# A change to a kernel

A Trainium2 kernel in raw Bass for eight cores. Each change is traced through the code before it is run; then its result is given, and at the end why.

## The inputs

From the reference program:

~~~python
D_MODEL = 1024
BATCH = 8
SEQ = 4096
DEPTH = 2
HEAD_DIM = 64
ATTN_GROUPS = ((128, 1), (512, 4), (2048, 16))
HEADS_PER_GROUP = 4
N_ATTN_HEADS = HEADS_PER_GROUP * len(ATTN_GROUPS)
ATTN_WIDTH = N_ATTN_HEADS * HEAD_DIM
ATTN_OUT_WIDTH = HEADS_PER_GROUP * HEAD_DIM
ROT_DIM = HEAD_DIM // 4
ROPE_THETA = 500000.0
POOL_WINDOWS = (2, 4, 8, 16)
POOL_WIDTH = D_MODEL // 2
POOL_GROUP = POOL_WIDTH // len(POOL_WINDOWS)
N_BRANCH = 2
IN_WIDTH = 3 * ATTN_WIDTH + POOL_WIDTH + N_BRANCH * D_MODEL
D_FF = (8 * D_MODEL // 3 + 127) // 128 * 128
CONV_WIDTH = 3
PLE_DIM = 256
DN_ALPHA = (2.0 * DEPTH) ** 0.25
DN_BETA = (8.0 * DEPTH) ** -0.25
LN_EPS = 1e-5
NEG_INF = -1e30
def setup_inputs(seed: int = 0) -> dict:
    key = jax.random.key(seed)
    ks = iter(jax.random.split(key, 32))
    def nrm(shape, scale):
        return jax.random.normal(next(ks), shape, jnp.float32) * scale
    return {
        "x": nrm((BATCH, SEQ, D_MODEL), 1.0),
        "p": nrm((DEPTH, BATCH, SEQ, PLE_DIM), 1.0),
        "ln0_g": 1.0 + nrm((D_MODEL,), 0.02),
        "ln0_b": nrm((D_MODEL,), 0.02),
        "w_in": nrm((DEPTH, D_MODEL, IN_WIDTH), D_MODEL ** -0.5),
        "w_attn_out": nrm((DEPTH, ATTN_OUT_WIDTH, D_MODEL), ATTN_OUT_WIDTH ** -0.5),
        "w_pool": nrm((DEPTH, len(POOL_WINDOWS), POOL_GROUP, POOL_GROUP), POOL_GROUP ** -0.5),
        "pool_scale": 1.0 + nrm((DEPTH, POOL_WIDTH), 0.02),
        "w_pool_out": nrm((DEPTH, POOL_WIDTH, D_MODEL), POOL_WIDTH ** -0.5),
        "w_o": nrm((DEPTH, D_MODEL, D_MODEL), DN_BETA * D_MODEL ** -0.5),
        "ln1_g": 1.0 + nrm((DEPTH, D_MODEL), 0.02),
        "ln1_b": nrm((DEPTH, D_MODEL), 0.02),
        "w_up": nrm((DEPTH, D_MODEL, 2 * D_FF), D_MODEL ** -0.5),
        "conv_w": nrm((DEPTH, CONV_WIDTH, 2 * D_FF), CONV_WIDTH ** -0.5),
        "conv_b": nrm((DEPTH, 2 * D_FF), 0.02),
        "w_down": nrm((DEPTH, D_FF, D_MODEL), DN_BETA * D_FF ** -0.5),
        "w_ple": nrm((DEPTH, PLE_DIM, D_MODEL), PLE_DIM ** -0.5),
        "w_ple_gate": nrm((DEPTH, D_MODEL, D_MODEL), D_MODEL ** -0.5),
        "ln2_g": 1.0 + nrm((DEPTH, D_MODEL), 0.02),
        "ln2_b": nrm((DEPTH, D_MODEL), 0.02),
    }
~~~

## The kernel

This version passes the check below. Parts that the changes do not touch are left out, as marked.

~~~python
import math
from contextlib import ExitStack
import numpy as np
import concourse.bass as bass
import concourse.mybir as mybir
from concourse.bass_utils import run_bass_kernel_spmd
F32 = mybir.dt.float32
BF16 = mybir.dt.bfloat16
AF = mybir.ActivationFunctionType
ALU = mybir.AluOpType
S = 4096
D = 1024
KC = 8
TB = 512
NB = S // TB
L = 2
IN_W = 4864
DFF = 2816
NFF = 22
PLE = 256
ALPHA = (2.0 * L) ** 0.25
EPS = 1e-5
DIL = (1, 4, 16)
ROPE_THETA = 500000.0
COMPUTE = ("pe", "act", "dve", "pool")
class _Rec:
    def __getattr__(self, name):
        def f(*a, **k):
            return (name, a, k)
        return f
class Sched:
    NDMA = 24
    def __init__(self, nc, es):
        self.nc = nc
        self.engs = ("pe", "act", "dve", "pool", "sp")
        self.ops = {e: [] for e in self.engs}
        self.cnt = {e: 0 for e in COMPUTE}
        self.sem = {e: es.enter_context(nc.semaphore("c_" + e)) for e in COMPUTE}
        self.nd = {"sp": self.NDMA, "pool": 2, "act": 12}
        self.dsem = {q: [es.enter_context(nc.semaphore("d_%s%d" % (q, i))) for i in range(self.nd[q])]
                     for q in ("sp", "pool", "act")}
        self.ndma = {"sp": 0, "pool": 0, "act": 0}
        self.waited = {e: {} for e in self.engs}
# ... lines 44 to 47 left out
    def _deps(self, eng, reads, writes):
        toks = []
# ... lines 50 to 71 left out
        return list(need.values())
    def _record(self, tok, reads, writes):
        for k in reads:
            lst = self.readers.setdefault(k, [])
# ... lines 76 to 80 left out
    def op(self, eng, fn, reads=(), writes=()):
        waits = self._deps(eng, reads, writes)
        self.cnt[eng] += 1
        tok = (self.sem[eng], self.cnt[eng], eng)
        self.ops[eng].append((waits, fn(_Rec()), self.sem[eng], 1))
        self._record(tok, reads, writes)
    def dma(self, q, out, in_, reads=(), writes=()):
        i = self.ndma[q]
        self.ndma[q] += 1
        sem = self.dsem[q][i % self.nd[q]]
        prev = 16 * (i // self.nd[q])
        val = prev + 16
        waits = self._deps(q, reads, writes)
        if prev > 0 and self.waited[q].get(id(sem), 0) < prev:
            waits.append((sem, prev))
            self.waited[q][id(sem)] = prev
        tok = (sem, val, "dma")
        self.ops[q].append((waits, ("dma_start", (), dict(out=out, in_=in_)), sem, 16))
        self._record(tok, reads, writes)
        self.all_dma_tokens.append(tok)
        return tok
    def barrier(self):
        toks = [(self.sem[e], self.cnt[e], "bar") for e in COMPUTE if self.cnt[e] > 0]
        latest = {}
        pool_sems = set(id(x) for x in self.dsem["pool"])
        for t in self.all_dma_tokens:
            if id(t[0]) in pool_sems:
                continue
            latest[id(t[0])] = t
        toks.extend((t[0], t[1], "bar") for t in latest.values())
        for e in self.engs:
            self.pending[e].extend(toks)
        self.lastw = {k: v for k, v in self.lastw.items() if isinstance(k, tuple) and k[0] == "wb"}
        self.readers = {}
    def final_wait(self, tokens):
        self.pending["sp"].extend(tokens)
        self.ops["sp"].append((self._deps("sp", (), ()), None, None, 0))
    def emit(self, block):
        def runner(e):
            def f(eng):
                for (waits, fn, sem, inc) in self.ops[e]:
                    for (s_, v_) in waits:
                        eng.wait_ge(s_, v_)
                    if fn is not None:
                        getattr(eng, fn[0])(*fn[1], **fn[2]).then_inc(sem, inc)
            return f
# ... lines 127 to 131 left out
WEIGHTS = [
# ... lines 133 to 136 left out
def build_program(n_layers=L, dump=False, stop=None):
    nc = bass.Bass("TRN2", target_bir_lowering=False)
    es = ExitStack()
    with es:
        def din(name, shape, dt=F32):
            return nc.dram_tensor(name, list(shape), dt, kind="ExternalInput").ap()
        xT = din("xT", [D, S])
        pT = din("pT", [L, PLE, S])
        wf = {n: din(n, [L * k * c // 1024, 1024]) for (n, k, c) in WEIGHTS}
        wb = {n: nc.dram_tensor(n + "_b", [L, k, c], BF16, kind="Internal").ap() for (n, k, c) in WEIGHTS}
# ... lines 147 to 155 left out
        yT = nc.dram_tensor("yT", [D, S], F32, kind="ExternalOutput").ap()
        hA = nc.dram_tensor("hA", [D, S], F32, kind="Internal").ap()
        hB = nc.dram_tensor("hB", [D, S], F32, kind="Internal").ap()
        hAb = nc.dram_tensor("hAb", [D, S], BF16, kind="Internal").ap()
        hBb = nc.dram_tensor("hBb", [D, S], BF16, kind="Internal").ap()
        dbg = {}
        if dump:
            for nm in ("d_h0", "d_h1", "d_h2"):
                dbg[nm] = nc.dram_tensor(nm, [D, S], F32, kind="ExternalOutput").ap()
            dbg["d_o"] = nc.dram_tensor("d_o", [128, 2 * S], F32, kind="ExternalOutput").ap()
        def fm(ap):
            return ap.rearrange("(k p) t -> p k t", p=128)
        sc = Sched(nc, es)
        ucount = [0]
        def uname(n):
            ucount[0] += 1
            return "%s_u%d" % (n, ucount[0])
        def sb(name, shape, dt=F32):
            return es.enter_context(nc.sbuf_tensor(name, list(shape), dt))
        ones_f = sb("ones_f", [128, 128])
# ... lines 176 to 181 left out
        lnv = sb("lnv_s", [128, 2 + 4 * L, KC])
        psc = sb("psc_s", [128, L, 4])
        cw = sb("cw_s", [128, L, 4, 2 * NFF])
        icnt = sb("icnt_s", [128, 2, 4, 8])
        banks = [es.enter_context(nc.psum_tensor("bank%d" % i, [128, 512], F32)) for i in range(7)]
        bankT = es.enter_context(nc.psum_tensor("bankT", [128, 1024], BF16))
        B8 = banks + [bankT.bitcast(F32)]
# ... lines 189 to 207 left out
        def issue_late_cast():
            if late_casts:
                a_ = late_casts.pop(0)
                sc.dma("pool", a_[0], a_[1], writes=[a_[2]])
        def issue_early_cast(after):
            if early_casts:
                a_ = early_casts.pop(0)
                sc.dma("pool", a_[0], a_[1], reads=after, writes=[a_[2]])
# ... lines 216 to 223 left out
        sc.op("dve", lambda e: e.tensor_copy(out=mask_b[:].rearrange("p a b -> p (a b)"), in_=mask_f[:]),
              reads=["mask_f"], writes=["mask_b"])
        def ln_acc(r, rkey, kc, tmp, eng="pool"):
            sq, acs, acq = tmp["sq"], tmp["acs"], tmp["acq"]
            j = kc % 2
            if kc == 0:
                sc.op("act", lambda e: e.activation(out=acq[:], in_=r[:, kc, :], func=AF.Square), reads=[(rkey, kc)], writes=["acq"])
                if eng == "pool":
                    sc.op("pool", lambda e: e.tensor_copy(out=acs[:], in_=r[:, kc, :]), reads=[(rkey, kc)], writes=["acs"])
                else:
                    sc.op("act", lambda e: e.activation(out=acs[:], in_=r[:, kc, :], func=AF.Copy), reads=[(rkey, kc)], writes=["acs"])
            else:
                sc.op("act", lambda e: e.activation(out=sq[:, j, :], in_=r[:, kc, :], func=AF.Square), reads=[(rkey, kc)], writes=[("sq", j)])
                sc.op(eng, lambda e: e.tensor_tensor(out=acs[:], in0=acs[:], in1=r[:, kc, :], op=ALU.add), reads=[(rkey, kc), "acs"], writes=["acs"])
                sc.op(eng, lambda e: e.tensor_tensor(out=acq[:], in0=acq[:], in1=sq[:, j, :], op=ALU.add), reads=[("sq", j), "acq"], writes=["acq"])
        def ln_stats(r, rkey, tmp):
            mean, var, acs, acq = tmp["mean"], tmp["var"], tmp["acs"], tmp["acq"]
            b_sum, b_sq = banks[5], banks[6]
# ... lines 242 to 254 left out
            sc.op("dve", lambda e: e.scalar_tensor_tensor(out=mean[:], in0=mean[:], scalar=-1.0, in1=var[:],
                                                          op0=ALU.mult, op1=ALU.mult),
                  reads=["mean", "var"], writes=["mean"])
        def ln_apply_steps(r, rkey, gi, bi, outs, outs_b, tmp, on_done=None, cast_eng="pool"):
            mean, var, yb = tmp["mean"], tmp["var"], tmp.get("yb")
            def chunk(kc):
                kk = (rkey, kc)
                sc.op("dve", lambda e: e.tensor_tensor(out=r[:, kc, :], in0=r[:, kc, :], in1=var[:], op=ALU.mult),
                      reads=[kk, "var"], writes=[kk])
                sc.op("dve", lambda e: e.tensor_tensor(out=r[:, kc, :], in0=r[:, kc, :], in1=mean[:], op=ALU.add),
                      reads=[kk, "mean"], writes=[kk])
                sc.op("act", lambda e: e.activation(out=r[:, kc, :], in_=r[:, kc, :], func=AF.Identity,
                                                    bias=lnv[:, bi, kc:kc + 1], scale=lnv[:, gi, kc:kc + 1]),
                      reads=[kk, "lnv"], writes=[kk])
                if outs_b:
                    if cast_eng == "act":
                        sc.op("act", lambda e: e.activation(out=yb[:, kc, :], in_=r[:, kc, :], func=AF.Copy), reads=[kk], writes=[("yb", kc)])
                    else:
                        sc.op(cast_eng, lambda e: e.tensor_copy(out=yb[:, kc, :], in_=r[:, kc, :]), reads=[kk], writes=[("yb", kc)])
            def fin():
                toks = []
                allk = [(rkey, kc) for kc in range(KC)]
                for (dap, dkey) in outs:
                    toks.append(sc.dma("act", dap, r[:], reads=allk, writes=[dkey]))
                for (dap, dkey) in outs_b:
                    sc.dma("act", dap, yb[:], reads=[("yb", kc) for kc in range(KC)], writes=[dkey])
                if on_done is not None:
                    on_done(toks)
            return [(lambda kc=kc: chunk(kc)) for kc in range(KC)] + [fin]
        final_tokens = []
        with ExitStack() as ph:
            def psb(name, shape, dt=F32):
                return ph.enter_context(nc.sbuf_tensor(uname(name), list(shape), dt))
# ... lines 288 to 301 left out
                for st_ in ln_apply_steps(r, rk, 0, 1, outs, [(fm(hAb)[:, :, bs], ("hAb", b))], tmp,
                                          on_done=(lambda toks: final_tokens.append(toks[-1])) if dump else None, cast_eng="act"):
                    st_()
            sc.barrier()
        for l in range(n_layers):
            g1, b1, g2, b2 = 2 + 4 * l, 3 + 4 * l, 4 + 4 * l, 5 + 4 * l
            lay = ExitStack()
            oT_all = lay.enter_context(nc.sbuf_tensor("oT_all%d" % l, [128, 2, S], BF16))
            with ExitStack() as ph:
                def psb(name, shape, dt=F32):
                    return ph.enter_context(nc.sbuf_tensor(uname(name), list(shape), dt))
                QT = [psb("QT%d" % g, [128, S], BF16) for g in range(3)]
                KT = [psb("KT%d" % g, [128, S], BF16) for g in range(3)]
                VT = [psb("VT%d" % g, [128, S], BF16) for g in range(3)]
# ... lines 316 to 491 left out
            with ExitStack() as ph:
                def psb(name, shape, dt=F32):
                    return ph.enter_context(nc.sbuf_tensor(uname(name), list(shape), dt))
# ... lines 495 to 518 left out
                nring = [0]
                def wload(wname, c0, width=512):
                    s_ = nring[0] % 6
                    nring[0] += 1
                    view = wb[wname][l].rearrange("(k p) n -> p k n", p=128)
                    sc.dma("sp", wr[:, s_, :, 0:width], view[:, :, c0:c0 + width], reads=[("wb", wname, l)], writes=[("wr", s_)])
                    return s_
                def load_block(b):
                    sl = b % 2
                    sc.dma("act", hb2[:, sl], fm(hAb)[:, :, b * TB:(b + 1) * TB], reads=[("hAb", b)], writes=[("hb", sl)])
                    if b > 0:
                        sc.dma("act", hh2[:, sl, :, 0:8], fm(hAb)[:, :, b * TB - 8:b * TB], reads=[("hAb", b - 1)], writes=[("hh0", sl)])
                    else:
                        sc.op("pool", lambda e: e.memset(hh2[:, sl, :, 0:8], 0.0), writes=[("hh0", sl)])
                    if b < NB - 1:
                        sc.dma("act", hh2[:, sl, :, 8:16], fm(hAb)[:, :, (b + 1) * TB:(b + 1) * TB + 8], reads=[("hAb", b + 1)], writes=[("hh1", sl)])
                    else:
                        sc.op("pool", lambda e: e.memset(hh2[:, sl, :, 8:16], 0.0), writes=[("hh1", sl)])
# ... lines 537 to 540 left out
                for b in (range(NB) if runD else ()):
# ... lines 542 to 639 left out
                    for oc in range(KC):
# ... lines 641 to 644 left out
                        for kc in range(KC):
                            sc.op("pe", lambda e, kc=kc, o4=o4, s_o=s_o, bk=bk: e.matmul(bk[:], wr[:, s_o, kc, o4:o4 + 128], mT[:, kc, :],
                                                                                    start=(kc == 0), stop=(kc == KC - 1)),
                                  reads=[("wr", s_o), ("mT", kc)], writes=[bkey])
                        sc.op("dve", lambda e, oc=oc, bk=bk: e.scalar_tensor_tensor(out=r[:, oc, :], in0=hf[:, oc, :], scalar=ALPHA, in1=bk[:],
                                                                                   op0=ALU.mult, op1=ALU.add),
                              reads=["hf", bkey], writes=[("r", oc)])
                        ln_acc(r, "r", oc, tmp)
                    ln_stats(r, "r", tmp)
                    outs = [(fm(hB)[:, :, bs], ("hB", b))]
                    if dump and l == 0:
                        outs.append((fm(dbg["d_h1"])[:, :, bs], ("d_h1", b)))
                    pend_steps = ln_apply_steps(r, "r", g1, b1, outs, [(fm(hBb)[:, :, bs], ("hBb", b))], tmp,
                                                on_done=(lambda toks: final_tokens.append(toks[-1])) if (dump and l == 0) else None)
                while pend_steps:
                    pend_steps.pop(0)()
                sc.barrier()
            with ExitStack() as ph:
                def psb(name, shape, dt=F32):
                    return ph.enter_context(nc.sbuf_tensor(uname(name), list(shape), dt))
                hf = psb("hfE", [128, KC, TB])
                hb2 = psb("hbE", [128, 2, KC, TB], BF16)
                hh2 = psb("hbhE", [128, 2, KC, 16], BF16)
                pf = psb("pfE", [128, 2, TB])
                pb = psb("pbE", [128, 2, TB], BF16)
                wr = psb("wrE", [128, 6, KC, 512], BF16)
                wple = psb("wple", [128, 2, 1024], BF16)
                aext = psb("aext", [128, 3, 514])
                yv = psb("yv", [128, 2, TB])
                yg = psb("yg", [128, 2, TB])
                gT = psb("gT", [128, NFF, TB], BF16)
                sg = psb("sgE", [128, 2, TB])
                r = psb("rE", [128, KC, TB])
                tmp = dict(sq=psb("sqE", [128, 2, TB]), mean=psb("meanE", [128, TB]), var=psb("varE", [128, TB]),
                           yb=psb("ybE", [128, KC, TB], BF16), acs=psb("acsE", [128, TB]), acq=psb("acqE", [128, TB]))
                sc.dma("sp", wple[:], wb["w_ple"][l].rearrange("(k p) n -> p k n", p=128), reads=[("wb", "w_ple", l)], writes=["wple"])
                wuv = wb["w_up"][l].rearrange("(k p) n -> p k n", p=128)
                wdv = wb["w_down"][l].rearrange("(k p) n -> p k n", p=128)
                wgv = wb["w_ple_gate"][l].rearrange("(k p) n -> p k n", p=128)
                nring = [0]
                def wload(wname, c0, width=512):
                    s_ = nring[0] % 6
                    nring[0] += 1
                    view = wb[wname][l].rearrange("(k p) n -> p k n", p=128)
                    sc.dma("sp", wr[:, s_, :, 0:width], view[:, :, c0:c0 + width], reads=[("wb", wname, l)], writes=[("wr", s_)])
                    return s_
                last = (l == n_layers - 1)
                def load_block(b):
                    sl = b % 2
                    sc.dma("act", hb2[:, sl], fm(hBb)[:, :, b * TB:(b + 1) * TB], reads=[("hBb", b)], writes=[("hb", sl)])
                    if b > 0:
                        sc.dma("act", hh2[:, sl, :, 0:8], fm(hBb)[:, :, b * TB - 8:b * TB], reads=[("hBb", b - 1)], writes=[("hh0", sl)])
                    else:
                        sc.op("pool", lambda e: e.memset(hh2[:, sl, :, 0:8], 0.0), writes=[("hh0", sl)])
                    if b < NB - 1:
                        sc.dma("act", hh2[:, sl, :, 8:16], fm(hBb)[:, :, (b + 1) * TB:(b + 1) * TB + 8], reads=[("hBb", b + 1)], writes=[("hh1", sl)])
                    else:
                        sc.op("pool", lambda e: e.memset(hh2[:, sl, :, 8:16], 0.0), writes=[("hh1", sl)])
                runE = stop not in ("A", "A2", "B", "C", "D")
                pend_steps = []
                if runE:
                    load_block(0)
                for b in (range(NB) if runE else ()):
                    bs = slice(b * TB, (b + 1) * TB)
                    sl = b % 2
                    if b + 1 < NB:
                        load_block(b + 1)
                    issue_late_cast()
                    sc.dma("act", hf[:], fm(hB)[:, :, bs], reads=[("hB", b)], writes=["hf"])
                    hb = hb2[:, sl]
                    hbh = hh2[:, sl, :, 7:9]
                    hbk = ("hb", sl)
                    hhk = [("hh0", sl), ("hh1", sl)]
                    sc.dma("act", pf[:], pT[l].rearrange("(k p) t -> p k t", p=128)[:, :, bs], writes=["pf"])
                    sc.op("pool", lambda e: e.tensor_copy(out=pb[:], in_=pf[:]), reads=["pf"], writes=["pb"])
                    n_a = 0
                    deferred = None
                    for i in range(NFF):
                        if i % 4 == 0:
                            wid = 512 if i + 4 <= NFF else 128 * (NFF - i)
                            s_v = wload("w_up", DFF + 128 * i, wid)
                            s_g = wload("w_up", 128 * i, wid)
                        o4 = (i % 4) * 128
                        jp = i % 2
                        for which in (0, 1):
                            s_w = s_v if which == 0 else s_g
                            ch = (NFF + i) if which == 0 else i
                            jm = n_a % 3
                            jh = 3 + n_a % 2
                            n_a += 1
                            bk, bkey = B8[jm], "bank%d" % jm
                            bh, bhkey = B8[jh], "bank%d" % jh
                            for kc in range(KC):
                                sc.op("pe", lambda e, kc=kc: e.matmul(bk[:], wr[:, s_w, kc, o4:o4 + 128], hb[:, kc, :],
                                                                      start=(kc == 0), stop=(kc == KC - 1)),
                                      reads=[("wr", s_w), hbk], writes=[bkey])
                            for kc in range(KC):
                                sc.op("pe", lambda e, kc=kc: e.matmul(bh[:, 0:2], wr[:, s_w, kc, o4:o4 + 128], hbh[:, kc, :],
                                                                      start=(kc == 0), stop=(kc == KC - 1)),
                                      reads=[("wr", s_w)] + hhk, writes=[bhkey])
                            yo, yk = (yv, ("yv", jp)) if which == 0 else (yg, ("yg", jp))
                            w0, w1, w2, bb = (cw[:, l, q, ch:ch + 1] for q in range(4))
                            ja = (n_a - 1) % 3
                            ak = ("aext", ja)
                            sc.op("act", lambda e: e.activation(out=aext[:, ja, 1:513], in_=bk[:], func=AF.Copy), reads=[bkey], writes=[ak])
                            sc.op("act", lambda e: e.activation(out=aext[:, ja, 0:514:513], in_=bh[:, 0:2], func=AF.Copy), reads=[bhkey], writes=[ak])
                            if which == 0:
                                sc.op("act", lambda e: e.activation(out=yo[:, jp, :], in_=bk[:], func=AF.Identity, bias=bb, scale=w1),
                                      reads=[bkey, "cw"], writes=[yk])
                            else:
                                sc.op("dve", lambda e: e.tensor_scalar(out=yo[:, jp, :], in0=aext[:, ja, 1:513], scalar1=w1, scalar2=bb,
                                                                       op0=ALU.mult, op1=ALU.add),
                                      reads=[ak, "cw"], writes=[yk])
                            sc.op("dve", lambda e: e.scalar_tensor_tensor(out=yo[:, jp, :], in0=aext[:, ja, 0:512], scalar=w0,
                                                                          in1=yo[:, jp, :], op0=ALU.mult, op1=ALU.add),
                                  reads=[ak, "cw", yk], writes=[yk])
                            sc.op("dve", lambda e: e.scalar_tensor_tensor(out=yo[:, jp, :], in0=aext[:, ja, 2:514], scalar=w2,
                                                                          in1=yo[:, jp, :], op0=ALU.mult, op1=ALU.add),
                                  reads=[ak, "cw", yk], writes=[yk])
                            if deferred is not None and which == 0:
                                deferred()
                                deferred = None
                        def fin(i=i, jp=jp):
                            sc.op("act", lambda e: e.activation(out=yg[:, jp, :], in_=yg[:, jp, :], func=AF.Gelu),
                                  reads=[("yg", jp)], writes=[("yg", jp)])
                            sc.op("pool", lambda e: e.tensor_tensor(out=gT[:, i, :], in0=yg[:, jp, :], in1=yv[:, jp, :], op=ALU.mult),
                                  reads=[("yg", jp), ("yv", jp)], writes=[("gT", i)])
                        deferred = fin
                        if i >= 1 and i % 2 == 1 and pend_steps:
                            pend_steps.pop(0)()
                    deferred()
                    deferred = None
                    while pend_steps:
                        pend_steps.pop(0)()
                    n_o = 0
                    for half in range(2):
                        s_wd = []
                        for piece in range(3):
                            cnt = min(8, NFF - 8 * piece)
                            s_ = nring[0] % 6
                            nring[0] += 1
                            sc.dma("sp", wr[:, s_, 0:cnt, :], wdv[:, 8 * piece:8 * piece + cnt, 512 * half:512 * half + 512],
                                   reads=[("wb", "w_down", l)], writes=[("wr", s_)])
                            s_wd.append(s_)
                        s_pg = wload("w_ple_gate", 512 * half)
                        for o_ in range(4):
                            oc = 4 * half + o_
                            o4 = 128 * o_
                            ocs = slice(128 * oc, 128 * oc + 128)
                            st_ = n_o % 2
                            n_o += 1
                            ids = (0, 1, 2) if st_ == 0 else (3, 4, 7)
                            X0, X1, X2 = (B8[q] for q in ids)
                            k0, k1, k2_ = ("bank%d" % q for q in ids)
                            for i in range(NFF):
                                sc.op("pe", lambda e, i=i, sw=s_wd[i // 8]: e.matmul(X0[:], wr[:, sw, i % 8, o4:o4 + 128], gT[:, i, :],
                                                                                 start=(i == 0), stop=(i == NFF - 1)),
                                      reads=[("wr", s_wd[i // 8]), ("gT", i)], writes=[k0])
                            for k2 in range(2):
                                sc.op("pe", lambda e, k2=k2: e.matmul(X1[:], wple[:, k2, ocs], pb[:, k2, :], start=(k2 == 0), stop=(k2 == 1)),
                                      reads=["wple", "pb"], writes=[k1])
                            for kc in range(KC):
                                sc.op("pe", lambda e, kc=kc: e.matmul(X2[:], wr[:, s_pg, kc, o4:o4 + 128], hb[:, kc, :],
                                                                      start=(kc == 0), stop=(kc == KC - 1)),
                                      reads=[("wr", s_pg), hbk], writes=[k2_])
                            sc.op("act", lambda e: e.activation(out=sg[:, st_, :], in_=X2[:], func=AF.Sigmoid), reads=[k2_], writes=[("sg", st_)])
                            sc.op("dve", lambda e: e.tensor_tensor(out=sg[:, st_, :], in0=X1[:], in1=sg[:, st_, :], op=ALU.mult),
                                  reads=[k1, ("sg", st_)], writes=[("sg", st_)])
                            sc.op("dve", lambda e: e.scalar_tensor_tensor(out=r[:, oc, :], in0=hf[:, oc, :], scalar=ALPHA, in1=X0[:],
                                                                          op0=ALU.mult, op1=ALU.add),
                                  reads=["hf", k0], writes=[("r", oc)])
                            sc.op("dve", lambda e: e.tensor_tensor(out=r[:, oc, :], in0=r[:, oc, :], in1=sg[:, st_, :], op=ALU.add),
                                  reads=[("r", oc), ("sg", st_)], writes=[("r", oc)])
                            ln_acc(r, "r", oc, tmp)
                    ln_stats(r, "r", tmp)
                    if last:
                        outs, outs_b = [(fm(yT)[:, :, bs], ("yT", b))], []
                    else:
                        outs, outs_b = [(fm(hA)[:, :, bs], ("hA", b))], [(fm(hAb)[:, :, bs], ("hAb", b))]
                    if dump and l == 0:
                        outs.append((fm(dbg["d_h2"])[:, :, bs], ("d_h2", b)))
                    def done(toks, last=last):
                        if last:
                            final_tokens.append(toks[0])
                        if dump and l == 0:
                            final_tokens.append(toks[-1])
                    pend_steps = ln_apply_steps(r, "r", g2, b2, outs, outs_b, tmp, on_done=done)
                while pend_steps:
                    pend_steps.pop(0)()
                sc.barrier()
            lay.close()
            while late_casts:
                issue_late_cast()
        sc.final_wait([(t[0], t[1], "fin") for t in final_tokens])
        with nc.Block() as block:
            sc.emit(block)
    return nc
def _consts():
    pos = np.arange(S, dtype=np.float32)
    inv_freq = (ROPE_THETA ** (-np.arange(0, 16, 2, dtype=np.float32) / 16.0)).astype(np.float32)
    ang = pos[None, :] * inv_freq[:, None]
    cos, sin = np.cos(ang).astype(np.float32), np.sin(ang).astype(np.float32)
    cosT = np.ones((128, S), np.float32)
# ... lines 848 to 871 left out
    return dict(cosT=cosT, sinT=sinT, rmat=rmat, ident=ident, mask3=mask3, icnt=icnt)
def _vec(v):
    return np.ascontiguousarray(np.asarray(v, np.float32).reshape(-1, 128).T)
# ... lines 875 to 880 left out
    lnv = np.zeros((128, 2 + 4 * L, KC), np.float32)
# ... lines 882 to 905 left out
def kernel(**inputs):
    nc = build_program()
    maps = make_in_maps(inputs, 8)
    res = run_bass_kernel_spmd(nc, maps, core_ids=list(range(8)))
    out = np.stack([np.ascontiguousarray(np.asarray(r["yT"], np.float32).T) for r in res.results], axis=0)
    return out.astype(np.float32)
~~~

## The check

Each version is built for the chip and then run in the instruction-level simulator with its race detector on. The run must end, and the outputs must be finite and agree with the reference within bounds. A version can fail by a data race, a semaphore race, a deadlock, NaN or inf, wrong values, a read of memory that it has not written, or a refusal by the build. The simulator fills memory that was never written with NaN and refuses most reads of bytes that still belong to an earlier tile.

## Change 1, to the kernel above

~~~diff
--- before.py
+++ after.py
@@ -17,6 +17,8 @@
 IN_W = 4864
 DFF = 2816
 NFF = 22
+TE = 456
+NE = -(-S // TE)
 PLE = 256
 ALPHA = (2.0 * L) ** 0.25
 EPS = 1e-5
@@ -662,122 +664,158 @@
             with ExitStack() as ph:
                 def psb(name, shape, dt=F32):
                     return ph.enter_context(nc.sbuf_tensor(uname(name), list(shape), dt))
-                hf = psb("hfE", [128, KC, TB])
-                hb2 = psb("hbE", [128, 2, KC, TB], BF16)
-                hh2 = psb("hbhE", [128, 2, KC, 16], BF16)
-                pf = psb("pfE", [128, 2, TB])
-                pb = psb("pbE", [128, 2, TB], BF16)
+                hf = psb("hfE", [128, KC, TE])
+                hb2 = psb("hbE", [128, 2, KC, TE + 2], BF16)
+                pf = psb("pfE", [128, 2, TE])
+                pb = psb("pbE", [128, 2, TE], BF16)
                 wr = psb("wrE", [128, 6, KC, 512], BF16)
                 wple = psb("wple", [128, 2, 1024], BF16)
-                aext = psb("aext", [128, 3, 514])
-                yv = psb("yv", [128, 2, TB])
-                yg = psb("yg", [128, 2, TB])
-                gT = psb("gT", [128, NFF, TB], BF16)
-                sg = psb("sgE", [128, 2, TB])
-                r = psb("rE", [128, KC, TB])
-                tmp = dict(sq=psb("sqE", [128, 2, TB]), mean=psb("meanE", [128, TB]), var=psb("varE", [128, TB]),
-                           yb=psb("ybE", [128, KC, TB], BF16), acs=psb("acsE", [128, TB]), acq=psb("acqE", [128, TB]))
+                yv = psb("yv", [128, 3, TE])
+                yg = psb("yg", [128, 3, TE])
+                gT = psb("gT", [128, NFF, TE], BF16)
+                sg = psb("sgE", [128, 2, TE])
+                r2 = psb("rE", [128, 2, KC, TE])
+                sq = psb("sqE", [128, 2, TE])
+                mean = psb("meanE", [128, TE])
+                var = psb("varE", [128, TE])
+                acs = psb("acsE", [128, TE])
+                acq = psb("acqE", [128, TE])
+                yb = psb("ybE", [128, KC, TE], BF16)
                 sc.dma("sp", wple[:], wb["w_ple"][l].rearrange("(k p) n -> p k n", p=128), reads=[("wb", "w_ple", l)], writes=["wple"])
-                wuv = wb["w_up"][l].rearrange("(k p) n -> p k n", p=128)
                 wdv = wb["w_down"][l].rearrange("(k p) n -> p k n", p=128)
-                wgv = wb["w_ple_gate"][l].rearrange("(k p) n -> p k n", p=128)
                 nring = [0]
+                nbank = [0]
+                last = (l == n_layers - 1)
                 def wload(wname, c0, width=512):
                     s_ = nring[0] % 6
                     nring[0] += 1
                     view = wb[wname][l].rearrange("(k p) n -> p k n", p=128)
                     sc.dma("sp", wr[:, s_, :, 0:width], view[:, :, c0:c0 + width], reads=[("wb", wname, l)], writes=[("wr", s_)])
                     return s_
-                last = (l == n_layers - 1)
+                def next_bank():
+                    q = nbank[0] % 8
+                    nbank[0] += 1
+                    return B8[q], "bank%d" % q
+                def spans(b):
+                    t0 = TE * b
+                    return t0, min(TE, S - t0)
                 def load_block(b):
                     sl = b % 2
-                    sc.dma("act", hb2[:, sl], fm(hBb)[:, :, b * TB:(b + 1) * TB], reads=[("hBb", b)], writes=[("hb", sl)])
-                    if b > 0:
-                        sc.dma("act", hh2[:, sl, :, 0:8], fm(hBb)[:, :, b * TB - 8:b * TB], reads=[("hBb", b - 1)], writes=[("hh0", sl)])
-                    else:
-                        sc.op("pool", lambda e: e.memset(hh2[:, sl, :, 0:8], 0.0), writes=[("hh0", sl)])
-                    if b < NB - 1:
-                        sc.dma("act", hh2[:, sl, :, 8:16], fm(hBb)[:, :, (b + 1) * TB:(b + 1) * TB + 8], reads=[("hBb", b + 1)], writes=[("hh1", sl)])
-                    else:
-                        sc.op("pool", lambda e: e.memset(hh2[:, sl, :, 8:16], 0.0), writes=[("hh1", sl)])
+                    t0, n = spans(b)
+                    lo, hi = max(t0 - 1, 0), min(t0 + n + 1, S)
+                    off = lo - (t0 - 1)
+                    keys = [("hBb", q) for q in range(lo // TB, (hi - 1) // TB + 1)]
+                    sc.dma("sp", hb2[:, sl, :, off:off + hi - lo], fm(hBb)[:, :, lo:hi], reads=keys, writes=[("hb", sl)])
+                    if b == 0:
+                        sc.op("pool", lambda e: e.memset(hb2[:, sl, :, 0:1], 0.0), writes=[("hbl", sl)])
+                    if b == NE - 1:
+                        sc.op("pool", lambda e: e.memset(hb2[:, sl, :, n + 1:n + 2], 0.0), writes=[("hbr", sl)])
+                def stats_steps(r, rk, n):
+                    def mm():
+                        b_sum, k_sum = next_bank()
+                        b_sq, k_sq = next_bank()
+                        sc.op("pe", lambda e: e.matmul(b_sum[:, 0:n], ones_f[:], acs[:, 0:n], start=True, stop=True), reads=["acs", "ones_f"], writes=[k_sum])
+                        sc.op("pe", lambda e: e.matmul(b_sq[:, 0:n], ones_f[:], acq[:, 0:n], start=True, stop=True), reads=["acq", "ones_f"], writes=[k_sq])
+                        sc.op("act", lambda e: e.activation(out=mean[:, 0:n], in_=b_sum[:, 0:n], func=AF.Copy, scale=1.0 / D), reads=[k_sum], writes=["mean"])
+                        sc.op("dve", lambda e: e.tensor_tensor(out=var[:, 0:n], in0=mean[:, 0:n], in1=mean[:, 0:n], op=ALU.mult), reads=["mean"], writes=["var"])
+                        sc.op("dve", lambda e: e.scalar_tensor_tensor(out=var[:, 0:n], in0=b_sq[:, 0:n], scalar=1.0 / D, in1=var[:, 0:n],
+                                                                      op0=ALU.mult, op1=ALU.subtract), reads=[k_sq, "var"], writes=["var"])
+                        sc.op("dve", lambda e: e.tensor_scalar(out=var[:, 0:n], in0=var[:, 0:n], scalar1=EPS, scalar2=None, op0=ALU.add), reads=["var"], writes=["var"])
+                    def root():
+                        sc.op("act", lambda e: e.activation(out=var[:, 0:n], in_=var[:, 0:n], func=AF.Sqrt), reads=["var"], writes=["var"])
+                        sc.op("dve", lambda e: e.reciprocal(out=var[:, 0:n], in_=var[:, 0:n]), reads=["var"], writes=["var"])
+                        sc.op("dve", lambda e: e.scalar_tensor_tensor(out=mean[:, 0:n], in0=mean[:, 0:n], scalar=-1.0, in1=var[:, 0:n],
+                                                                      op0=ALU.mult, op1=ALU.mult), reads=["mean", "var"], writes=["mean"])
+                    return [mm, root]
+                def apply_steps(r, rk, b, n, t0):
+                    def chunk(kc):
+                        kk = (rk, kc)
+                        sc.op("dve", lambda e: e.tensor_tensor(out=r[:, kc, 0:n], in0=r[:, kc, 0:n], in1=var[:, 0:n], op=ALU.mult), reads=[kk, "var"], writes=[kk])
+                        sc.op("dve", lambda e: e.tensor_tensor(out=r[:, kc, 0:n], in0=r[:, kc, 0:n], in1=mean[:, 0:n], op=ALU.add), reads=[kk, "mean"], writes=[kk])
+                    def affine(kc):
+                        kk = (rk, kc)
+                        if not last:
+                            sc.op("act", lambda e: e.activation(out=yb[:, kc, 0:n], in_=r[:, kc, 0:n], func=AF.Identity,
+                                                                bias=lnv[:, b2, kc:kc + 1], scale=lnv[:, g2, kc:kc + 1]), reads=[kk, "lnv"], writes=[("yb", kc)])
+                        sc.op("act", lambda e: e.activation(out=r[:, kc, 0:n], in_=r[:, kc, 0:n], func=AF.Identity,
+                                                            bias=lnv[:, b2, kc:kc + 1], scale=lnv[:, g2, kc:kc + 1]), reads=[kk, "lnv"], writes=[kk])
+                    def store():
+                        allk = [(rk, kc) for kc in range(KC)]
+                        dst = yT if last else hA
+                        tok = sc.dma("act", fm(dst)[:, :, t0:t0 + n], r[:, :, 0:n], reads=allk, writes=[("hE", l, b)])
+                        if last:
+                            final_tokens.append(tok)
+                        else:
+                            sc.dma("act", fm(hAb)[:, :, t0:t0 + n], yb[:, :, 0:n], reads=[("yb", kc) for kc in range(KC)], writes=[("hEb", l, b)])
+                    out = [lambda: chunk(0)]
+                    for kc in range(1, KC):
+                        out.append(lambda kc=kc: (affine(kc - 1), chunk(kc)))
+                    out.append(lambda: affine(KC - 1))
+                    out.append(store)
+                    return out
                 runE = stop not in ("A", "A2", "B", "C", "D")
-                pend_steps = []
+                pend = []
                 if runE:
                     load_block(0)
-                for b in (range(NB) if runE else ()):
-                    bs = slice(b * TB, (b + 1) * TB)
+                for b in (range(NE) if runE else ()):
+                    t0, n = spans(b)
                     sl = b % 2
-                    if b + 1 < NB:
-                        load_block(b + 1)
+                    hb = hb2[:, sl]
+                    hbk = [("hb", sl), ("hbl", sl), ("hbr", sl)]
+                    r = r2[:, sl]
+                    rk = "r%d" % sl
                     issue_late_cast()
-                    sc.dma("act", hf[:], fm(hB)[:, :, bs], reads=[("hB", b)], writes=["hf"])
-                    hb = hb2[:, sl]
-                    hbh = hh2[:, sl, :, 7:9]
-                    hbk = ("hb", sl)
-                    hhk = [("hh0", sl), ("hh1", sl)]
-                    sc.dma("act", pf[:], pT[l].rearrange("(k p) t -> p k t", p=128)[:, :, bs], writes=["pf"])
-                    sc.op("pool", lambda e: e.tensor_copy(out=pb[:], in_=pf[:]), reads=["pf"], writes=["pb"])
-                    n_a = 0
                     deferred = None
                     for i in range(NFF):
                         if i % 4 == 0:
                             wid = 512 if i + 4 <= NFF else 128 * (NFF - i)
                             s_v = wload("w_up", DFF + 128 * i, wid)
                             s_g = wload("w_up", 128 * i, wid)
+                        if i == 8:
+                            hkeys = [("hB", q) for q in range(t0 // TB, (t0 + n - 1) // TB + 1)]
+                            sc.dma("sp", hf[:, :, 0:n], fm(hB)[:, :, t0:t0 + n], reads=hkeys, writes=["hf"])
+                            sc.dma("sp", pf[:, :, 0:n], pT[l].rearrange("(k p) t -> p k t", p=128)[:, :, t0:t0 + n], writes=["pf"])
+                            if b + 1 < NE:
+                                load_block(b + 1)
+                        if i == 16:
+                            sc.op("act", lambda e: e.activation(out=pb[:, :, 0:n], in_=pf[:, :, 0:n], func=AF.Copy), reads=["pf"], writes=["pb"])
                         o4 = (i % 4) * 128
-                        jp = i % 2
+                        jp = i % 3
                         for which in (0, 1):
                             s_w = s_v if which == 0 else s_g
                             ch = (NFF + i) if which == 0 else i
-                            jm = n_a % 3
-                            jh = 3 + n_a % 2
-                            n_a += 1
-                            bk, bkey = B8[jm], "bank%d" % jm
-                            bh, bhkey = B8[jh], "bank%d" % jh
+                            bk, bkey = next_bank()
                             for kc in range(KC):
-                                sc.op("pe", lambda e, kc=kc: e.matmul(bk[:], wr[:, s_w, kc, o4:o4 + 128], hb[:, kc, :],
+                                sc.op("pe", lambda e, kc=kc: e.matmul(bk[:, 0:n + 2], wr[:, s_w, kc, o4:o4 + 128], hb[:, kc, 0:n + 2],
                                                                       start=(kc == 0), stop=(kc == KC - 1)),
-                                      reads=[("wr", s_w), hbk], writes=[bkey])
-                            for kc in range(KC):
-                                sc.op("pe", lambda e, kc=kc: e.matmul(bh[:, 0:2], wr[:, s_w, kc, o4:o4 + 128], hbh[:, kc, :],
-                                                                      start=(kc == 0), stop=(kc == KC - 1)),
-                                      reads=[("wr", s_w)] + hhk, writes=[bhkey])
+                                      reads=[("wr", s_w)] + hbk, writes=[bkey])
                             yo, yk = (yv, ("yv", jp)) if which == 0 else (yg, ("yg", jp))
                             w0, w1, w2, bb = (cw[:, l, q, ch:ch + 1] for q in range(4))
-                            ja = (n_a - 1) % 3
-                            ak = ("aext", ja)
-                            sc.op("act", lambda e: e.activation(out=aext[:, ja, 1:513], in_=bk[:], func=AF.Copy), reads=[bkey], writes=[ak])
-                            sc.op("act", lambda e: e.activation(out=aext[:, ja, 0:514:513], in_=bh[:, 0:2], func=AF.Copy), reads=[bhkey], writes=[ak])
-                            if which == 0:
-                                sc.op("act", lambda e: e.activation(out=yo[:, jp, :], in_=bk[:], func=AF.Identity, bias=bb, scale=w1),
-                                      reads=[bkey, "cw"], writes=[yk])
-                            else:
-                                sc.op("dve", lambda e: e.tensor_scalar(out=yo[:, jp, :], in0=aext[:, ja, 1:513], scalar1=w1, scalar2=bb,
-                                                                       op0=ALU.mult, op1=ALU.add),
-                                      reads=[ak, "cw"], writes=[yk])
-                            sc.op("dve", lambda e: e.scalar_tensor_tensor(out=yo[:, jp, :], in0=aext[:, ja, 0:512], scalar=w0,
-                                                                          in1=yo[:, jp, :], op0=ALU.mult, op1=ALU.add),
-                                  reads=[ak, "cw", yk], writes=[yk])
-                            sc.op("dve", lambda e: e.scalar_tensor_tensor(out=yo[:, jp, :], in0=aext[:, ja, 2:514], scalar=w2,
-                                                                          in1=yo[:, jp, :], op0=ALU.mult, op1=ALU.add),
-                                  reads=[ak, "cw", yk], writes=[yk])
+                            sc.op("act", lambda e: e.activation(out=yo[:, jp, 0:n], in_=bk[:, 1:n + 1], func=AF.Identity, bias=bb, scale=w1),
+                                  reads=[bkey, "cw"], writes=[yk])
+                            sc.op("dve", lambda e: e.scalar_tensor_tensor(out=yo[:, jp, 0:n], in0=bk[:, 0:n], scalar=w0,
+                                                                          in1=yo[:, jp, 0:n], op0=ALU.mult, op1=ALU.add),
+                                  reads=[bkey, "cw", yk], writes=[yk])
+                            sc.op("dve", lambda e: e.scalar_tensor_tensor(out=yo[:, jp, 0:n], in0=bk[:, 2:n + 2], scalar=w2,
+                                                                          in1=yo[:, jp, 0:n], op0=ALU.mult, op1=ALU.add),
+                                  reads=[bkey, "cw", yk], writes=[yk])
                             if deferred is not None and which == 0:
                                 deferred()
                                 deferred = None
                         def fin(i=i, jp=jp):
-                            sc.op("act", lambda e: e.activation(out=yg[:, jp, :], in_=yg[:, jp, :], func=AF.Gelu),
+                            sc.op("act", lambda e: e.activation(out=yg[:, jp, 0:n], in_=yg[:, jp, 0:n], func=AF.Gelu),
                                   reads=[("yg", jp)], writes=[("yg", jp)])
-                            sc.op("pool", lambda e: e.tensor_tensor(out=gT[:, i, :], in0=yg[:, jp, :], in1=yv[:, jp, :], op=ALU.mult),
+                            sc.op("pool", lambda e: e.tensor_tensor(out=gT[:, i, 0:n], in0=yg[:, jp, 0:n], in1=yv[:, jp, 0:n], op=ALU.mult),
                                   reads=[("yg", jp), ("yv", jp)], writes=[("gT", i)])
                         deferred = fin
-                        if i >= 1 and i % 2 == 1 and pend_steps:
-                            pend_steps.pop(0)()
+                        if pend and i >= 1:
+                            pend.pop(0)()
                     deferred()
-                    deferred = None
-                    while pend_steps:
-                        pend_steps.pop(0)()
+                    while pend:
+                        pend.pop(0)()
                     n_o = 0
                     for half in range(2):
+                        s_pg = wload("w_ple_gate", 512 * half)
                         s_wd = []
                         for piece in range(3):
                             cnt = min(8, NFF - 8 * piece)
@@ -786,51 +824,46 @@
                             sc.dma("sp", wr[:, s_, 0:cnt, :], wdv[:, 8 * piece:8 * piece + cnt, 512 * half:512 * half + 512],
                                    reads=[("wb", "w_down", l)], writes=[("wr", s_)])
                             s_wd.append(s_)
-                        s_pg = wload("w_ple_gate", 512 * half)
                         for o_ in range(4):
                             oc = 4 * half + o_
                             o4 = 128 * o_
                             ocs = slice(128 * oc, 128 * oc + 128)
                             st_ = n_o % 2
                             n_o += 1
-                            ids = (0, 1, 2) if st_ == 0 else (3, 4, 7)
-                            X0, X1, X2 = (B8[q] for q in ids)
-                            k0, k1, k2_ = ("bank%d" % q for q in ids)
+                            X1, k1 = next_bank()
+                            X2, k2_ = next_bank()
+                            X0, k0 = next_bank()
+                            for kc in range(KC):
+                                sc.op("pe", lambda e, kc=kc: e.matmul(X2[:, 0:n], wr[:, s_pg, kc, o4:o4 + 128], hb[:, kc, 1:n + 1],
+                                                                      start=(kc == 0), stop=(kc == KC - 1)),
+                                      reads=[("wr", s_pg)] + hbk, writes=[k2_])
+                            for k2 in range(2):
+                                sc.op("pe", lambda e, k2=k2: e.matmul(X1[:, 0:n], wple[:, k2, ocs], pb[:, k2, 0:n], start=(k2 == 0), stop=(k2 == 1)),
+                                      reads=["wple", "pb"], writes=[k1])
                             for i in range(NFF):
-                                sc.op("pe", lambda e, i=i, sw=s_wd[i // 8]: e.matmul(X0[:], wr[:, sw, i % 8, o4:o4 + 128], gT[:, i, :],
+                                sc.op("pe", lambda e, i=i, sw=s_wd[i // 8]: e.matmul(X0[:, 0:n], wr[:, sw, i % 8, o4:o4 + 128], gT[:, i, 0:n],
                                                                                  start=(i == 0), stop=(i == NFF - 1)),
                                       reads=[("wr", s_wd[i // 8]), ("gT", i)], writes=[k0])
-                            for k2 in range(2):
-                                sc.op("pe", lambda e, k2=k2: e.matmul(X1[:], wple[:, k2, ocs], pb[:, k2, :], start=(k2 == 0), stop=(k2 == 1)),
-                                      reads=["wple", "pb"], writes=[k1])
-                            for kc in range(KC):
-                                sc.op("pe", lambda e, kc=kc: e.matmul(X2[:], wr[:, s_pg, kc, o4:o4 + 128], hb[:, kc, :],
-                                                                      start=(kc == 0), stop=(kc == KC - 1)),
-                                      reads=[("wr", s_pg), hbk], writes=[k2_])
-                            sc.op("act", lambda e: e.activation(out=sg[:, st_, :], in_=X2[:], func=AF.Sigmoid), reads=[k2_], writes=[("sg", st_)])
-                            sc.op("dve", lambda e: e.tensor_tensor(out=sg[:, st_, :], in0=X1[:], in1=sg[:, st_, :], op=ALU.mult),
+                            sc.op("act", lambda e: e.activation(out=sg[:, st_, 0:n], in_=X2[:, 0:n], func=AF.Sigmoid), reads=[k2_], writes=[("sg", st_)])
+                            sc.op("dve", lambda e: e.tensor_tensor(out=sg[:, st_, 0:n], in0=X1[:, 0:n], in1=sg[:, st_, 0:n], op=ALU.mult),
                                   reads=[k1, ("sg", st_)], writes=[("sg", st_)])
-                            sc.op("dve", lambda e: e.scalar_tensor_tensor(out=r[:, oc, :], in0=hf[:, oc, :], scalar=ALPHA, in1=X0[:],
+                            sc.op("dve", lambda e: e.scalar_tensor_tensor(out=sg[:, st_, 0:n], in0=hf[:, oc, 0:n], scalar=ALPHA, in1=sg[:, st_, 0:n],
                                                                           op0=ALU.mult, op1=ALU.add),
-                                  reads=["hf", k0], writes=[("r", oc)])
-                            sc.op("dve", lambda e: e.tensor_tensor(out=r[:, oc, :], in0=r[:, oc, :], in1=sg[:, st_, :], op=ALU.add),
-                                  reads=[("r", oc), ("sg", st_)], writes=[("r", oc)])
-                            ln_acc(r, "r", oc, tmp)
-                    ln_stats(r, "r", tmp)
-                    if last:
-                        outs, outs_b = [(fm(yT)[:, :, bs], ("yT", b))], []
-                    else:
-                        outs, outs_b = [(fm(hA)[:, :, bs], ("hA", b))], [(fm(hAb)[:, :, bs], ("hAb", b))]
-                    if dump and l == 0:
-                        outs.append((fm(dbg["d_h2"])[:, :, bs], ("d_h2", b)))
-                    def done(toks, last=last):
-                        if last:
-                            final_tokens.append(toks[0])
-                        if dump and l == 0:
-                            final_tokens.append(toks[-1])
-                    pend_steps = ln_apply_steps(r, "r", g2, b2, outs, outs_b, tmp, on_done=done)
-                while pend_steps:
-                    pend_steps.pop(0)()
+                                  reads=["hf", ("sg", st_)], writes=[("sg", st_)])
+                            sc.op("dve", lambda e: e.tensor_tensor(out=r[:, oc, 0:n], in0=X0[:, 0:n], in1=sg[:, st_, 0:n], op=ALU.add),
+                                  reads=[k0, ("sg", st_)], writes=[(rk, oc)])
+                            rk_ = (rk, oc)
+                            if oc == 0:
+                                sc.op("act", lambda e: e.activation(out=acq[:, 0:n], in_=r[:, 0, 0:n], func=AF.Square), reads=[rk_], writes=["acq"])
+                            else:
+                                jq = oc % 2
+                                sc.op("act", lambda e: e.activation(out=sq[:, jq, 0:n], in_=r[:, oc, 0:n], func=AF.Square), reads=[rk_], writes=[("sq", jq)])
+                                a0, a0k = (r[:, 0, 0:n], (rk, 0)) if oc == 1 else (acs[:, 0:n], "acs")
+                                sc.op("pool", lambda e: e.tensor_tensor(out=acs[:, 0:n], in0=a0, in1=r[:, oc, 0:n], op=ALU.add), reads=[a0k, rk_], writes=["acs"])
+                                sc.op("pool", lambda e: e.tensor_tensor(out=acq[:, 0:n], in0=acq[:, 0:n], in1=sq[:, jq, 0:n], op=ALU.add), reads=["acq", ("sq", jq)], writes=["acq"])
+                    pend = stats_steps(r, rk, n) + apply_steps(r, rk, b, n, t0)
+                while pend:
+                    pend.pop(0)()
                 sc.barrier()
             lay.close()
             while late_casts:
~~~

### Trace

**Step 1. The diff in order.**
- Constants: `TE = 456`, `NE = 9`, since 456·8 = 3648 < 4096 ≤ 4104.
- Buffers: `hh2` and `aext` go, `hb2` becomes 458 wide, `yv`/`yg` get three slots, and `r2` two slots. The other tiles shrink to 456.
- `next_bank` rotates all of `B8`.
- `load_block` moves to the sp queue, with one DMA plus edge memsets under `hbl`/`hbr`.
- `stats_steps` and `apply_steps` replace the shared helpers. Stores use keys `("hE", l, b)` and `("hEb", l, b)`.
- The loop loads `hf`, `pf` and the next block at `i == 8`, and casts `pb` on ACT at `i == 16`.
- Up-projection: one matmul group of n+2 columns. The convolution reads PSUM directly.
- Down: gate first, then PLE, then `w_down`. The residual folds into `sg`, and the statistics accumulate inline.

**Step 2. Space.** Bytes per partition, new: hf 14592, hb2 14656, pf 3648, pb 1824, wr 49152, wple 4096, yv and yg 10944, gT 20064, sg 3648, r2 29184, sq 3648, mean/var/acs/acq 7296, yb 7296. The total is 170048. The old list sums to 170520, so this phase shrinks by 472 bytes.

**Step 3. Window arithmetic.** Block 0: lo = 0, hi = 457, off = 1, so the DMA fills columns 1..457 and the memset fills column 0. Block 4: t0 = 1824, lo = 1823, hi = 2281, off = 0, 458 columns. Block 8: t0 = 3648, n = 448, lo = 3647, hi = 4096, so columns 0..448 come from DMA and 449 from `hb2[:, sl, :, n + 1:n + 2]`. The matmul reads `0:n + 2`, which is 0..449. Every column read has a writer.

**Step 4. Do the separate edge keys leave an unordered write?** Block 2's DMA overwrites column 0 of slot 0, which the pool memset wrote under `("hbl", 0)`. The DMA names only `("hb", 0)`. Its readers are block 0's matmuls, and those read `[("wr", s_w)] + hbk`, which includes `hbl`. The memset therefore precedes them, and the DMA follows them. In block 8 the memset of column 449 names `("hbr", 0)`, whose recorded readers are the matmuls of blocks 0, 2, 4 and 6; block 6's matmuls had waited for the DMA that wrote that column. Block 8's DMA ends at column 448, so it is disjoint from the memset. The bodies of `_deps` and `_record` are partly left out; the printed `reads`/`writes` name the needed edges.

**Step 5. The move to the sp queue.** After the barrier every engine has the pending tokens of phase D, including the latest token of each act DMA semaphore. The first sp instruction is the `wple` load, so `load_block(0)` behind it issues after D's `hBb` stores have completed. At `i == 8` of block b, the load of b+1 needs the matmuls of b−1, all recorded earlier. Each wait points to an earlier recorded instruction and each queue keeps its order, so no cycle forms. Semaphore reuse still goes through `prev`, which demands the full previous 16·k before the next DMA on that semaphore; this agrees with the Trainium skill's DMA page, where only the full count means the data landed.

**Step 6. PSUM.** 458 fp32 columns take 1832 bytes, inside one 2 KiB bank. Each group has `start=(kc == 0)` and owns its bank. Could ACT and DVE meet in one bank? ACT reads `bk[:, 1:n + 1]` and writes `yk`; the first DVE operation reads `yk`, so it follows. The second DVE operation comes later on the same key. A matmul that reuses the bank eight allocations later writes `bkey`, with those ACT and DVE reads recorded. The PSUM page says that even two reads collide in a bank and quadrant, so the `yk` edge is essential, and it is present. `mm` takes two separate banks, one read by ACT and one by DVE. Banks 5 and 6, formerly for statistics, carry no unfinished work past the barrier.

**Step 7. Operand rules.** Both convolution operations have one PSUM tensor input, `bk`, and one SBUF input, `yo`. The `r` write has only `X0` in PSUM, and the `sg` multiply only `X1`. Pool operations touch SBUF only. `hb[:, kc, 1:n + 1]` starts two bytes into a row, a legal multiple for bf16 under the SBUF page's element alignment rule. All SBUF operands start at partition 0, so quadrants agree.

**Step 8. Convolution values.** Bank column j+1 is token t0+j. ACT gives w1·a[t]+bb, `bk[:, 0:n]` supplies a[t−1], and `bk[:, 2:n + 2]` supplies a[t+1]. Zeroed edge inputs give zero projections, as the removed halo did. The gate uses 1..n, the same tokens as `hf`, `pf` and the store.

**Step 9. Weight ring.** Up uses six pairs, 12 slots; each half uses four, so 20 per block. At most four slots are needed together out of six. For i = 20, `wid` = 256 covers i = 20 and 21. `piece` 2 has `cnt` = 6, rows 16..21. Keys `("wr", s_)` guard reuse.

**Step 10. Statistics.** At oc = 0 only `acq` is written. At oc = 1 `acs` becomes r0 + r1 on Pool, and `acq` gains `sq[1]`; through oc = 7 both hold eight chunks. `mm` runs at i = 1 of the next block, and `while pend` drains before the next down stage. Thus `acs` and `acq` are read before being rewritten, with PE recorded as reader. `root` yields 1/σ and −mean/σ, and `chunk` applies r/σ − mean/σ. The fill of `ones_f` and most of `ln_stats` are left out; the arithmetic is right if the tile holds ones, as its name says.

**Step 11. Deferred closures.** `pend` runs in the next trip, when `r`, `rk`, `n` and `t0` have changed. Are stale values used? `stats_steps(r, rk, n)` and `apply_steps(r, rk, b, n, t0)` receive them as parameters, and `kc` is bound by default argument. There are 12 steps, with slots i = 1..21. `fin` reads `n` in its own block. `sc.op` evaluates its lambda at once through `fn(_Rec())`. For block 8 the final `while pend` runs with its own 448.

**Step 12. Reused buffers.** `r2` slot 0 is rewritten by block 2; block 0's store read all `("r0", kc)`. DVE in `chunk` waits for the ACT square and Pool sums through `(rk, kc)`. In `affine`, `yb` is taken from `r` before ACT overwrites it. `pb` is written after the `pf` DMA, with the previous block's PLE matmuls as its readers. `hf` is reloaded after the previous block's DVE readers.

**Step 13. Renamed store keys.** The next layer reads `hA`/`hAb` under `("hA", b)`/`("hAb", b)`, which no longer match `("hE", l, b)`/`("hEb", l, b)`. The barrier closes this: it drops non-`wb` keys and gives all engines the latest act DMA tokens. The last layer's nine stores all enter `final_tokens`.

**Step 14. Weighing.** No fault survives. The riskiest new access is the pair of direct PSUM reads by ACT and DVE, closed by `reads=[bkey, "cw", yk]`; next are the renamed stores, closed by `sc.barrier()`. Remaining doubt lies in the unprinted parts. The forecast is a pass.

Verdict before the run: it passes the check (chance of passing: 90 in 100).

### Result

The version failed with a data race.

~~~text
RaceCondition: Single-core race (core 0)
WRITE(hbE_u55) without proper synchronization with prior op WRITE(hbE_u55) that updates d_sp13 to 64, but this WRITE only waited on d_sp13 >= 48. The prior op is SDMA packets on HWDGE queue of SP (qSPDynamicHW) engines 0,1,2,3,4,5,6,7,8,9,10,11,12,13,14,15 (#85 on engine 0).
The two writes touch different bytes of one aligned 4-byte SBUF block, which the hardware read-modify-writes as a unit.
Prior Instruction I-59023 :  SP DMACopy out=[dt.bfloat16@hbE_u55_set+1:[[7328, 128], [458, 8], [1, 457]]] in=[dt.bfloat16@hBb_set:[[4096, 128], [524288, 8], [1, 457]]] queue=qSPDynamicHW mode=Copy oob_is_err=True cce_op=AluOpType.bypass single_packet=False ant_dge_precooked=True  update:S[d_sp13]+=16
Current Instruction I-55626 :  PL Memset out=[dt.bfloat16@hbE_u55_set:[[7328, 128], [458, 8]]] mode=Const constant=0  update:S[c_pool]++1
~~~

## Trying a fix

The message pairs two writes of `hbE_u55`: an SP DMA writing 457 bf16 columns from element 1, raising `d_sp13` to 64, and a Pool memset of column 0 that waited only for 48. In block 0, `off` = 1, so column 0 is bytes 0-1 and column 1 bytes 2-3 of one 4-byte block, which is rewritten as a unit. Change 1 gave the memset only `("hbl", sl)` and the DMA only `("hb", sl)`, so nothing orders them. Steps 3 and 4 tested for disjoint bytes only. Block 8 repeats the slip: the DMA ends at column 448 (bytes 896-897) and the memset takes column 449 (898-899); rows are 916 bytes, a multiple of four. With the recorded order kept, each memset needs its block's DMA as predecessor. Naming `("hb", sl)` among its writes supplies that and keeps the layout.

~~~diff
--- before.py
+++ after.py
@@ -708,7 +708,7 @@
                     sc.dma("sp", hb2[:, sl, :, off:off + hi - lo], fm(hBb)[:, :, lo:hi], reads=keys, writes=[("hb", sl)])
                     if b == 0:
-                        sc.op("pool", lambda e: e.memset(hb2[:, sl, :, 0:1], 0.0), writes=[("hbl", sl)])
+                        sc.op("pool", lambda e: e.memset(hb2[:, sl, :, 0:1], 0.0), writes=[("hb", sl), ("hbl", sl)])
                     if b == NE - 1:
-                        sc.op("pool", lambda e: e.memset(hb2[:, sl, :, n + 1:n + 2], 0.0), writes=[("hbr", sl)])
+                        sc.op("pool", lambda e: e.memset(hb2[:, sl, :, n + 1:n + 2], 0.0), writes=[("hb", sl), ("hbr", sl)])
                 def stats_steps(r, rk, n):
                     def mm():
~~~

Each memset now waits for the DMA recorded just before it on `("hb", sl)`, and the matmuls wait for the memset, so both edges close. No space or count changes. Pool waits for an SP load that needs only earlier matmuls (block 6's, for block 8), so no cycle forms. All other column ranges of `hb2` start and end on whole 4-byte blocks. A second fault hidden behind this one remains the main risk, together with the left-out body of `_deps`. Chance of passing: 88 in 100.

The patched version passed the check.

The pass shows that the two hunks together cure the reported race; neither hunk was tested alone, nor the version on a chip. "Steps 3 and 4 tested for disjoint bytes only" is wrong: Step 3 checked writers. "needs only earlier matmuls" omits `prev` and, for block 0, the barrier. "All other column ranges" fails for the gate's read `1:n + 1`.

## Why change 1 failed

The deciding rule comes from the message: in SBUF, a DMA write and an engine's write to one aligned 4-byte block need an order even where their bytes differ, because the block is read-modify-written as a unit. Before the change the two halves of an `hh2` row were 16 bytes each, so unlike keys were safe there.

Whether a chip would be harmed is unclear. The message says the hardware does this. The Trainium skill's DMA page ties read-modify-write to transfers under 512 B, against runs of 914 bytes in block 0 and 898 in block 8 here; its SBUF page records that DMAs write exactly the intended bytes at such addresses.

The trace in hindsight. Step 4 went wrong. It asked whether the separate edge keys leave an unordered write, then closed block 8 with "so it is disjoint from the memset", taking byte disjointness as enough. For block 0 it ordered the memset only against block 2's DMA and did not set it beside the DMA issued by the same `load_block(0)` call. Its closing claim that the printed `reads`/`writes` name the needed edges is therefore false, and so is Step 14's "No fault survives", which rests on it. Step 14's "Remaining doubt lies in the unprinted parts" fails too, since the fault stood in printed lines. Apart from the cause, Step 1's "The other tiles shrink to 456" is wrong for `wr` and `wple`, whose shapes do not change.

The printed code gave the numbers: a 2-byte element, `off` of 1 in block 0, and one DMA column beside one memset column at each edge. The message did not report block 8's pair; the second hunk of the patched version orders it.

Step 2's totals, 170048 and 170520, recount correctly.

To carry over. When a change lets a DMA write and an engine's write reach neighbouring SBUF bytes, round both byte ranges out to aligned 4-byte blocks; if they meet, check that a wait, an explicit drain or a chain of waits orders the two writes.
